# A change to a kernel

A Trainium2 kernel in raw Bass. Each change is traced through the code before it is run; then its result is given, and at the end why.

## The inputs

From the reference program:

~~~python
D_MODEL = 1024
BATCH = 1
SEQ = 1024
DEPTH = 1
RWKV_HEADS = 8
RWKV_HEAD_DIM = 64
RWKV_DIM = RWKV_HEADS * RWKV_HEAD_DIM
DECAY_LORA = 64
ICLR_LORA = 64
GATE_LORA = 128
RWKV_GN_EPS = 64e-5
FOX_HEADS = 8
FOX_HEAD_DIM = 64
FOX_DIM = FOX_HEADS * FOX_HEAD_DIM
Q_BLOCK = 128
SSM_HEADS = 16
SSM_HEAD_DIM = 64
SSM_DIM = SSM_HEADS * SSM_HEAD_DIM
SSM_GROUPS = 2
SSM_STATE = 128
CONV_WIDTH = 4
SSD_CHUNK = 128
SSM_CONV_DIM = SSM_DIM + 2 * SSM_GROUPS * SSM_STATE
NORM_EPS = 1e-5
N_BRANCHES = 3
RWKV_COLS = 3 * RWKV_DIM + DECAY_LORA + ICLR_LORA + GATE_LORA
FOX_COLS = 3 * FOX_DIM + FOX_HEADS
SSM_COLS = SSM_DIM + SSM_CONV_DIM + SSM_HEADS
GATE_COLS = N_BRANCHES * D_MODEL
OFF_FOX = RWKV_COLS
OFF_SSM = OFF_FOX + FOX_COLS
OFF_GATE = OFF_SSM + SSM_COLS
IN_COLS = OFF_GATE + GATE_COLS
N_EXPERTS = 32
N_EXPERT_GROUPS = 4
EXPERTS_PER_GROUP = N_EXPERTS // N_EXPERT_GROUPS
TOP_K = 2
D_EXPERT = 512
DISPATCH_BLOCK = 128
DEEPNORM_ALPHA = (2 * DEPTH) ** 0.25
~~~

The reference program's inputs, by name, type and shape:

~~~text
x: float32 [1, 1024, 1024]
w_in: float32 [1, 1024, 8984]
rwkv_mu: float32 [1, 1792]
rwkv_w0: float32 [1, 512]
rwkv_w_up: float32 [1, 64, 512]
rwkv_a0: float32 [1, 512]
rwkv_a_up: float32 [1, 64, 512]
rwkv_g_up: float32 [1, 128, 512]
rwkv_k_k: float32 [1, 512]
rwkv_k_a: float32 [1, 512]
rwkv_r_k: float32 [1, 512]
rwkv_gn_g: float32 [1, 512]
rwkv_gn_b: float32 [1, 512]
fox_f_bias: float32 [1, 8]
ssm_conv_w: float32 [1, 4, 1536]
ssm_conv_b: float32 [1, 1536]
ssm_dt_bias: float32 [1, 16]
ssm_a_log: float32 [1, 16]
ssm_d: float32 [1, 16]
ssm_norm_g: float32 [1, 1024]
gate_bias: float32 [1, 3, 1024]
w_br_rwkv: float32 [1, 512, 1024]
w_br_fox: float32 [1, 512, 1024]
w_br_ssm: float32 [1, 1024, 1024]
w_out: float32 [1, 1024, 1024]
ln1_g: float32 [1, 1024]
ln1_b: float32 [1, 1024]
router_w: float32 [1024, 32]
router_bias: float32 [32]
exp_w_gate: float32 [1, 32, 1024, 512]
exp_w_up: float32 [1, 32, 1024, 512]
exp_w_down: float32 [1, 32, 512, 1024]
ln2_g: float32 [1, 1024]
ln2_b: float32 [1, 1024]
~~~

## The kernel

This version passes the check below. Parts that the changes do not touch are left out, as marked.

~~~python
from contextlib import ExitStack
import numpy as np
import concourse.bass as bass
from concourse import mybir
F32 = mybir.dt.float32
F32R = mybir.dt.float32r
BF16 = mybir.dt.bfloat16
I32 = mybir.dt.int32
U32 = mybir.dt.uint32
ALU = mybir.AluOpType
ACT = mybir.ActivationFunctionType
AX = mybir.AxisListType
P = 128
D = 1024
T = 1024
KD = D // P
NT = T // P
HALF = 512
RH, HD = 8, 64
RT = RH * HD // P
FH = 8
SH, SG, SN = 16, 2, 128
ST = SH * HD // P
NCONV = 12
TAPS = 4
E, EG, EPG = 32, 4, 8
DE = 512
FF = DE // P
# ... lines 29 to 35 left out
T_R, T_K, T_V, T_WA, T_G = 0, 4, 8, 12, 13
# ... lines 37 to 78 left out
    def __init__(self, eng, sem, per_round=0):
        self.eng, self.sem, self.n, self.base, self.per_round = eng, sem, 0, 0, per_round
# ... lines 81 to 89 left out
class Space:
# ... lines 91 to 102 left out
    def sb(self, name, shape, dt=F32):
        return self.ctx.enter_context(self.nc.sbuf_tensor(f"{self.stage}_sb_{name}", shape, dt))
    def ps(self, name, shape, dt=F32):
        return self.ctx.enter_context(self.nc.psum_tensor(f"{self.stage}_ps_{name}", shape, dt))
    def sem(self, name):
        self.sems.append(self.nc.alloc_semaphore(f"{self.stage}_{name}"))
        return self.sems[-1]
# ... lines 110 to 117 left out
    m, at = (k.rwkv_mats, at - RWKV_MATS) if MATS[name] >= RWKV_MATS else (k.mats, at)
    return m[:, MATS[name] + at:MATS[name] + at + n]
def times(nc, out, lhs, rhs, start, stop):
    nc.tensor.matmul(out, lhs[0], rhs[0], start=start, stop=False)
    nc.tensor.matmul(out, lhs[0], rhs[1], start=False, stop=False)
    return nc.tensor.matmul(out, lhs[1], rhs[0], start=False, stop=stop)
# ... lines 124 to 127 left out
    for half in halves:
        at = slice(half * HALF, (half + 1) * HALF)
# ... lines 130 to 141 left out
        self.high, self.low = [k.next_high, s.sb("w_high", [P, KD, P], F32R)], [k.next_low, s.sb("w_low", [P, KD, P], F32R)]
# ... lines 143 to 165 left out
        self.high, self.low = [k.next_high, s.sb("w_high", [P, KD, P], F32R)], [k.next_low, s.sb("w_low", [P, KD, P], F32R)]
# ... lines 167 to 183 left out
        at = slice(j * self.HK, (j + 1) * self.HK)
# ... lines 185 to 193 left out
        self.high, self.low = ([t[:, b * self.HK:(b + 1) * self.HK, :] for b in range(2)] for t in (k.next_high, k.next_low))
# ... lines 195 to 209 left out
def transpose_x(nc, k):
    with Space(nc, "xt") as s:
        xs = [k.slab[:, t, :] for t in range(NT)]
        N_PS = 4
        ps = [s.ps(f"t{b}", [P, KD, P]) for b in range(N_PS)]
        w, warm = s.sb("w", [P, KD, P]), s.sb("warm", [P, 1])
        ident_in, consts_in, warmed = (s.sem(n) for n in ("ident_in", "consts_in", "warmed"))
        w_in, w_rounded, w_stood, w_ready = (s.sem(n) for n in ("w_in", "w_rounded", "w_stood", "w_ready"))
# ... lines 218 to 264 left out
def rwkv_inputs(nc, k):
    with Space(nc, "ri") as s:
# ... lines 267 to 282 left out
        (projected, lora_w, lora_a, norm_sum, bonus_sum, pairs_done, turned, v_turned) = (s.sem(n) for n in (
            "projected", "lora_w", "lora_a", "norm_sum", "bonus_sum", "pairs_done", "turned", "v_turned"))
# ... lines 285 to 296 left out
        tiles = [T_WA, T_G] + [t + i for i in range(RT) for t in (T_K, T_R)] + [T_V + i for i in range(RT)]
# ... lines 298 to 309 left out
        with s.block() as block:
# ... lines 311 to 632 left out
            def _(dve):
# ... lines 634 to 639 left out
                def mix(out, ps, t, sem):
                    stt(out[:, 1:T], flat(ps)[:, 0:T - 1], col(k, "mu", t), out[:, 1:T], ALU.mult, ALU.add).then_inc(sem, 1)
# ... lines 642 to 710 left out
def rwkv_chunks(nc, k):
    with Space(nc, "rc") as s:
# ... lines 713 to 719 left out
        x, xt = ([k.room[:, 5 + 2 * n + b, :].rearrange("p (h t) -> p h t", h=RH) for b in range(2)] for n in range(2))
# ... lines 721 to 737 left out
        def rows(m, at):
            return slice(2 * m * BLK + at * BLK, 2 * m * BLK + at * BLK + BLK)
        def side(n):
# ... lines 741 to 756 left out
        with s.block() as block:
            @block.sync
            def _(sp):
                def step(front, back):
                    if front is None:
                        return
                    c, b, early = front
# ... lines 764 to 789 left out
            def _(pe):
                mm = nc.tensor.matmul
# ... lines 792 to 805 left out
                def products(front, back, n):
                    c, b, early = front
# ... lines 808 to 820 left out
                def level(front, n):
                    c, b, early = front
# ... lines 823 to 923 left out
            def _(dve):
# ... lines 925 to 930 left out
                def step(front, back):
                    if front is not None:
                        c, b, early = front
# ... lines 934 to 960 left out
            def _(act):
                copy = nc.scalar.copy
# ... lines 963 to 975 left out
                def level(front, n):
                    c, b, early = front
# ... lines 978 to 1019 left out
def rwkv_merge(nc, k):
    with Space(nc, "ro") as s:
# ... lines 1022 to 1025 left out
        high_o, low_o = (s.sb(f"{n}_o", [P, RT, T], F32R) for n in ("high", "low"))
        w_b = s.sb("w_b", [P, RT, P])
        high_b, low_b = ([s.sb(f"{m}_b{b}", [P, RT, P], F32R) for b in range(2)] for m in ("high", "low"))
        gate = [k.room[:, KD + b, :] for b in range(2)]
        w = k.merged[:, KD - 1, :].rearrange("p (a c) -> p a c", a=KD)
        w_in, w_rounded, w_stood, w_ready = (s.sem(n) for n in ("w_in", "w_rounded", "w_stood", "w_ready"))
# ... lines 1032 to 1040 left out
        half_done, half_merged = s.sem("half_done"), s.sem("half_merged")
# ... lines 1042 to 1216 left out
DT_AT, SMALL = 32, 48
def fox_project(nc, k):
    with Space(nc, "fp") as s:
# ... lines 1220 to 1222 left out
        high_small, low_small = (s.sb(f"{n}_small", [P, KD, SMALL], F32R) for n in ("high", "low"))
        qk_high, qk_low = ([s.sb(f"qk_{n}{b}", [P, T], F32R) for b in range(2)] for n in ("high", "low"))
        c_high, c_low = (s.sb(f"c_{n}", [FH, T], F32R) for n in ("high", "low"))
        raw, ab, ln, sums = (k.room[0:SMALL, 6 + n, :] for n in range(4))
# ... lines 1227 to 1231 left out
        ps = [s.ps(f"t{b}", [P, 2, HALF]) for b in range(2)]
# ... lines 1233 to 1402 left out
def fox_attend(nc, k):
    with Space(nc, "fa") as s:
# ... lines 1405 to 1419 left out
        w_in, w_rounded, w_stood, w_ready = (s.sem(n) for n in ("w_in", "w_rounded", "w_stood", "w_ready"))
# ... lines 1421 to 1441 left out
        with s.block() as block:
# ... lines 1443 to 1461 left out
            def _(pe):
# ... lines 1463 to 1465 left out
                mm = nc.tensor.matmul
# ... lines 1467 to 1606 left out
                v.tensor_scalar(far[:, :], mat(k, "before"), NEG, None, ALU.mult).then_inc(consts, 1)
# ... lines 1608 to 1648 left out
def ssm_inputs(nc, k):
    with Space(nc, "si") as s:
# ... lines 1651 to 1654 left out
        ps = [s.ps(f"t{b}", [P, 2, HALF]) for b in range(2)]
        ps_t = s.ps("turn", [P, NT, P])
        projected, copied, convolved, silu_done, kept, turned, turn_copied = (s.sem(n) for n in (
# ... lines 1658 to 1663 left out
        def tiles(eng, body):
            with eng.Fori(0, ST // 2) as i:
                for b in range(2):
                    body(2 * i + b, b, True)
            for t in range(ST, NCONV):
                body(t, t % 2, t < n_turned)
        with s.block() as block:
# ... lines 1671 to 1682 left out
            def _(pe):
# ... lines 1684 to 1690 left out
                def body(t, b, turn, first=False):
                    pe.wait_ge(copied, t + 1)
                    w.project(nc, k, ps[b], t, b).then_inc(projected, 1)
                    if not first:
                        turn_tile(t - 1, 1 - b)
# ... lines 1696 to 1707 left out
            def _(act):
# ... lines 1709 to 1716 left out
                def body(t, b, turn):
                    copy_in(t, b)
                    act.wait_ge(convolved, t + 3)
                    act.wait_ge(kept, t + 1)
                    if turn:
                        act.wait_ge(turned, t + 1)
                    nc.scalar.activation(out[b][:, :], acc[b][:, :], ACT.Silu).then_inc(silu_done, 1)
                    if turn and isinstance(t, int):
                        act.wait_ge(turned, t + 3)
                        nc.scalar.copy(k.ssm_tok[:, :, bass.ts(t, P)], ps_t[:, :, :]).then_inc(turn_copied, 1)
# ... lines 1727 to 1756 left out
            def _(dve):
# ... lines 1758 to 1767 left out
                def body(t, b, turn):
                    link = Chain(dve, last)
                    link.base = t * 3
                    dve.wait_ge(copied, t + 3)
                    dve.wait_ge(silu_done, t + 1)
                    a = acc[b][:, :]
                    link(nc.vector.tensor_scalar(a, raw[:, 8:8 + T], tap(t, 3), col(k, "conv_b", t), ALU.mult, ALU.add))
                    for n in (2, 1):
                        link(nc.vector.scalar_tensor_tensor(a, raw[:, 5 + n:5 + n + T], tap(t, n), a, ALU.mult, ALU.add))
                    nc.vector.scalar_tensor_tensor(a, raw[:, 5:5 + T], tap(t, 0), a, ALU.mult, ALU.add
                                                   ).then_inc(convolved, 1)
# ... lines 1779 to 1796 left out
def ssm_mix(nc, k):
    PAIRS, PER = SH // 2, ST // SG
    with Space(nc, "sm") as s:
# ... lines 1800 to 1824 left out
        with s.block() as block:
            @block.sync
            def _(sp):
                def rows(h):
# ... lines 1829 to 1856 left out
            def _(pe):
                mm = nc.tensor.matmul
# ... lines 1859 to 2006 left out
            def _(dve):
# ... lines 2008 to 2026 left out
                def mask(h):
# ... lines 2028 to 2030 left out
                    v.tensor_tensor(lm[h % 2][:, :, :], lm[h % 2][:, :, :], cb[:, h // (SH // SG)], ALU.mult).then_inc(m_ready, 1)
# ... lines 2032 to 2091 left out
def merge_branch(nc, k, n, made):
    n_c, at, o = RT, n * RT, k.mixer_oT
    with Space(nc, f"mg{n}") as s:
        w_b = s.sb("w_b", [P, RT, P])
        high_b, low_b = ([s.sb(f"{m}_b{b}", [P, RT, P], F32R) for b in range(2)] for m in ("high", "low"))
# ... lines 2097 to 2101 left out
        b_in, b_rounded, b_ready, b_stood, o_rounded, o_ready = (s.sem(m) for m in (
            "b_in", "b_rounded", "b_ready", "b_stood", "o_rounded", "o_ready"))
        g_done, b_done, g_ready, merged, termed, summing, before_in, stored = (s.sem(m) for m in (
# ... lines 2105 to 2108 left out
        made_gate, made_in, rest_in = kept + [k.room[:, KD, :]], s.sem("made_in"), s.sem("rest_in")
# ... lines 2110 to 2115 left out
        def tiles(eng, body):
            for i in range(KD):
                body(i, i % 2)
        with s.block() as block:
            @block.sync
            def _(sp):
# ... lines 2122 to 2132 left out
                with sp.Fori(0, KD - 1) as i:
                    sp.wait_ge(merged, i + 3)
# ... lines 2135 to 2150 left out
            def _(pe):
                pe.sem_inc(g_done, 2)
                pe.sem_inc(b_done, 2)
                for r in range(KD // 2):
                    for b in range(2):
# ... lines 2156 to 2159 left out
                        pe.wait_ge(o_ready, n_c)
# ... lines 2161 to 2169 left out
            def _(act):
# ... lines 2171 to 2178 left out
                for c in range(n_c):
                    nc.scalar.copy(high_o[c], o[:, c, :]).then_inc(o_rounded, 1)
                act.wait_ge(b_in, 16)
                for sem, at in ((before_in, slice(0, 2)), (rest_in, slice(2, KD))):
                    act.dma_start(k.merged[:, at, :], k.merged_d[at].rearrange("i p t -> p i t")).then_inc(sem, 16)
# ... lines 2184 to 2189 left out
                act.dma_start(made_gate[-1][:, :], k.gates_d[made[-1]]).then_inc(last_in, 16)
                act.wait_ge(last_in, 16)
            @block.vector
            def _(dve):
                dve.sem_inc(termed, 2)
                dve.sem_inc(merged, 2)
                for c in range(n_c):
                    dve.wait_ge(o_rounded, c + 1)
                    nc.vector.tensor_tensor(low_o[c], o[:, c, :], high_o[c], ALU.subtract).then_inc(o_ready, 1)
                dve.wait_ge(before_in, 16)
                def term(i, b):
# ... lines 2201 to 2203 left out
                    else:
                        g = made_gate[i - n_own][:, :]
                        dve.wait_ge(made_in, 16 * (len(made) - 1))
# ... lines 2207 to 2211 left out
                    nc.vector.tensor_tensor(tile_of(k.merged, i), tile_of(k.merged, i), g, ALU.add).then_inc(merged, 1)
                    dve.wait_ge(merged, i + 3)
                    dve.sem_inc(termed, 1)
                for i in range(KD - 1):
                    term(i, i % 2)
# ... lines 2217 to 2222 stand in the diff
        term = [k.ssm_zs, k.ssm_acc]
        banks = [s.ps(f"g{b}", [P, 2, HALF]) for b in range(4)]
        ps = banks[2:] + banks[:2]
        (used, gate_kept, o_rounded, o_ready, termed, summed, before_in) = (s.sem(m) for m in (
            "used", "gate_kept", "o_rounded", "o_ready", "termed", "summed", "before_in"))
        y_gated, y_squared, squares_summed, root_done, inv_done, normed, eps_set = (s.sem(m) for m in (
            "y_gated", "y_squared", "squares_summed", "root_done", "inv_done", "normed", "eps_set"))
        PER = ST // SG
        last, eps = k.ssm[:, ST - 1, :], s.sb("eps", [P, 1])
        made_in, n_own = s.sem("made_in"), KD - len(GATES_IN_SI)
# ... lines 2233 to 2238 stand in the diff
            return p[:, :, :].rearrange("p a b -> p (a b)")
        with s.block() as block:
            @block.sync
            def _(sp):
                w.start(sp)
# ... lines 2244 to 2251 stand in the diff
            def _(pool):
                for t in range(1, n_own + KD):
                    w.cut(pool, t, t % 2)
            @block.tensor
            def _(pe):
                pe.sem_inc(used, 2)
                for t in range(n_own):
# ... lines 2259 to 2262 left out
                    if t == n_own - 1:
                        pe.wait_ge(w.ready, t + 2)
                        for half in range(2):
                            m = project_parts(nc, ps[t % 4], (w.high[t % 2], w.low[t % 2]), (k.x_high, k.x_low), (half,))
# ... lines 2267 to 2271 left out
                    if t == 0:
                        pe.wait_ge(y_squared, 1)
                        for half in range(2):
                            at = slice(half * HALF, (half + 1) * HALF)
# ... lines 2276 to 2278 left out
                for i in range(KD):
# ... lines 2280 to 2285 left out
                    for half in range(2):
                        q = slice(half * HALF, (half + 1) * HALF)
                        for c in range(ST):
                            if i == 0:
                                pe.wait_ge(o_ready, half * ST + c + 1)
                            last = times(nc, ps[t % 4][:, half, :], (w.high[t % 2][:, c, :], w.low[t % 2][:, c, :]),
                                         (k.x_high[:, c, q], k.x_low[:, c, q]), c == 0, c == ST - 1)
                        if i == KD - 1 and half == 0:
                            last.then_inc(half_done, 1)
                    last.then_inc(used, 1)
            @block.scalar
            def _(act):
                act.dma_start(k.merged[:, :, :], k.merged_d.rearrange("i p t -> p i t")).then_inc(before_in, 16)
# ... lines 2299 to 2309 left out
                for i in range(n_own):
# ... lines 2311 to 2313 left out
                    if i == n_own - 2:
                        act.wait_ge(half_left, 1)
                        act.wait_ge(normed, PER)
                        for half in range(2):
                            if half == 1:
# ... lines 2319 to 2324 stand in the diff
                nc.vector.scalar_tensor_tensor(last, last, col(k, "ssm_d", ST - 1), flat(k.last_y), ALU.mult, ALU.add).then_inc(taken, 1)
                dve.wait_ge(taken, 1)
                nc.vector.tensor_tensor(last[:, P:T], last[:, P:T], k.last_grow[:, P:T], ALU.add).then_inc(grow_added, 1)
# ... lines 2328 to 2332 left out
                for t in range(PER, ST):
                    nc.vector.scalar_tensor_tensor(k.ssm[:, t, :], k.ssm[:, t, :], col(k, "norm_g", t), k.ssm_acc[:, :],
                                                   ALU.mult, ALU.mult).then_inc(normed, 1)
                dve.wait_ge(normed, PER)
                for half in range(2):
                    for c in range(ST):
                        dve.wait_ge(o_rounded, half * ST + c + 1)
                        nc.vector.tensor_tensor(k.x_low[:, c, tokens[half]], k.ssm[:, c, tokens[half]],
                                                k.x_high[:, c, tokens[half]], ALU.subtract).then_inc(o_ready, 1)
                dve.wait_ge(before_in, 16)
                for i in range(KD - 1):
# ... lines 2344 to 2348 left out
                    dve.wait_ge(used, n_own + i + 3)
                    if i >= 2:
                        dve.wait_ge(summed, i - 1)
                    nc.vector.tensor_tensor(term[b][:, :], gates[i], flat(ps[(n_own + i) % 4]), ALU.mult).then_inc(termed, 1)
                    dve.wait_ge(termed, i + 1)
                    nc.vector.tensor_tensor(k.merged[:, i, :], k.merged[:, i, :], term[b][:, :], ALU.add).then_inc(summed, 1)
                i, b = KD - 1, (KD - 1) % 2
                dve.wait_ge(made_in, 16 * len(GATES_IN_SI))
                dve.wait_ge(summed, i - 1)
                for half, ready in ((0, (half_done, 1)), (1, (used, n_own + KD + 2))):
                    at = tokens[half]
                    dve.wait_ge(*ready)
                    nc.vector.tensor_tensor(term[b][:, at], gates[i][:, at], ps[(n_own + i) % 4][:, half, :], ALU.mult
# ... lines 2362 to 2367 stand in the diff
    v = nc.vector
    link(v.bn_stats(stats[:, 0, :], r[:, 0:HALF]))
    v.bn_stats(stats[:, 1, :], r[:, HALF:D]).then_inc(halves, 1)
# ... lines 2371 to 2373 left out
    link(v.scalar_tensor_tensor(r[:, :], r[:, :], mv[:, 0:1], ln[:, 0, :], ALU.subtract, ALU.mult))
    wait_root()
    link(v.reciprocal(sd[:, :], sd[:, :]))
    return v.scalar_tensor_tensor(out, r[:, :], sd[:, :], ln[:, 1, :], ALU.mult, ALU.add)
def choose_experts(nc, k, link, bias, grids, rows, lo, hi):
# ... lines 2379 to 2381 left out
    best, first, score, g1 = (t[:, 0:n_t * EG] for t in rows)
# ... lines 2383 to 2403 left out
    link(ts(eq, eq, 1.0, -NEG, ALU.subtract, ALU.mult))
    link(tt(cand, cand, eq, ALU.add))
    first_of_max(cand, idx_of, n_t, E, oh1, g1[:, 0:n_t], cand)
# ... lines 2407 to 2421 stand in the diff
        rows = [s.sb(n, [P, NT * EG]) for n in ("best", "first", "score", "g1")]
        picks, IDLE_PRODUCTS = s.sem("picks"), 18
        ps = [s.ps(f"t{b}", [P, 2, HALF]) for b in range(2)]
        ps_t = s.ps("turn", [P, KD, P])
# ... lines 2426 to 2432 stand in the diff
             "ln_in", "router_in", "projected", "mixed", "aggregated", "root_done", "x1_ready", "turned",
             "turn_copied", "logits_done", "logits_copied", "aff_ready", "eps_set", "last",
# ... lines 2435 to 2451 stand in the diff
                sp.dma_start(b_r[:, :], k.router_b.partition_broadcast(P)).then_inc(router_in, 16)
                def load(t, b):
                    sp.dma_start(r[b][:, :], x_rows[bass.ds(t, 1)].rearrange("a p d -> (a p) d")).then_inc(x_in[b], 16)
                def store(t, b):
                    sp.wait_ge(x1_ready, t + 3)
                    sp.dma_start(x1_rows[bass.ds(t, 1)].rearrange("a p d -> (a p) d"), x1[b][:, :]).then_inc(stored[b], 16)
                load(0, 0)
                load(1, 1)
                with sp.Fori(0, NT // 2 - 1) as i:
# ... lines 2461 to 2466 left out
                    sp.wait_ge(stored[b], 16 + 8 * NT)
            @block.gpsimd
            def _(pool):
# ... lines 2470 to 2476 stand in the diff
                pe.sem_inc(projected, 2)
                def mix(t, b, halves=(0, 1)):
                    if halves[0] == 0:
# ... lines 2480 to 2493 stand in the diff
                    for c in range(KD):
                        m = nc.tensor.transpose(ps_t[:, c, :], x1[b][:, c * P:(c + 1) * P], mat(k, "ident"))
                    m.then_inc(turned, 1)
                def logits(t, b):
                    pe.wait_ge(turn_copied, t + 3)
                    pe.wait_ge(logits_copied, t + 1)
# ... lines 2500 to 2506 stand in the diff
                with pe.Fori(1, NT // 2 - 1) as i:
                    for b in range(2):
                        mix(2 * i + b, b)
                        turn(2 * i + b - 1, 1 - b)
                        logits(2 * i + b - 2, b)
                mix(NT - 2, 0)
# ... lines 2513 to 2515 left out
                mix(NT - 1, 1, (0,))
                turn(NT - 2, 0)
                mix(NT - 1, 1, (1,))
# ... lines 2519 to 2525 stand in the diff
            def _(act):
                act.sem_inc(turn_copied, 2)
# ... lines 2528 to 2537 stand in the diff
                def out_of_psum(t, b):
                    act.wait_ge(turned, t + 3)
                    act.wait_ge(logits_done, t + 1)
                    nc.scalar.copy(xt[b][:, :, :], ps_t[:, :, :]).then_inc(turn_copied, 1)
                def keep_logits(t, b):
                    act.wait_ge(logits_done, t + 3)
                    nc.scalar.copy(k.aff[:, bass.ds(t, 1), :].rearrange("p a e -> p (a e)"), ps_l[b][:, 0:E]
# ... lines 2545 to 2551 left out
                with act.Fori(1, NT // 2 - 1) as i:
# ... lines 2553 to 2574 left out
            def _(dve):
# ... lines 2576 to 2579 left out
                dve.sem_inc(turned, 2)
                def rest(t, b):
                    dve.wait_ge(high_ready, t + 1)
# ... lines 2583 to 2593 stand in the diff
                    link = Chain(dve, last)
                    link.base = t * 3
                    dve.wait_ge(x_in[b], (t - b) * 8 + 16)
                    dve.wait_ge(projected, t + 3)
# ... lines 2598 to 2602 left out
                    layer_norm(nc, dve, link, r[b], x1[b][:, :], ln, mv, stats, sd, halves, stood, (aggregated, 1, t + 1),
                               lambda: dve.wait_ge(root_done, t + 1)).then_inc(x1_ready, 1)
                with dve.Fori(0, NT // 2 - 1) as i:
                    for b in range(2):
                        norm(2 * i + b, b)
                        rest(2 * i + b + 2, b)
# ... lines 2609 to 2614 left out
                choose_experts(nc, k, picking, b_r, grids, rows, 0, NT - 2)
# ... lines 2616 to 2619 left out
def route(nc, k):
    with Space(nc, "rt") as s:
# ... lines 2622 to 2626 left out
        before = s.sb("before", [P, NT + 1, E])
# ... lines 2628 to 2630 left out
        block_expert, rows = s.sb("block_expert", [P, 16]), s.sb("rows", [P, 16])
# ... lines 2632 to 2640 left out
        (last, picked, counted, ranked, listed, slots_done, high_done, done, cleared) = (s.sem(n) for n in (
            "last", "picked", "counted", "ranked", "listed", "slots_done", "high_done", "done", "cleared"))
        with s.block() as block:
            @block.vector
            def _(dve):
# ... lines 2646 to 2696 left out
                v.scalar_tensor_tensor(k.slot_token[:, :], listed_rows, float(UNUSED), fold[:, :], ALU.add, ALU.add).then_inc(done, 1)
                ts(k.slot_row[:, :], listed_rows, float(UNUSED), None, ALU.add).then_inc(done, 1)
                dve.wait_ge(done, 2)
            @block.tensor
            def _(pe):
                mm = nc.tensor.matmul
                pe.wait_ge(picked, 2)
                mm(ps_count[:, 0:E], mat(k, "ones"), before[:, NT, :], start=True, stop=True).then_inc(counted, 1)
                mm(ps_rank[:, :, :], mat(k, "before"), both[:, :, :], start=True, stop=False)
                mm(ps_rank[:, :, :], mat(k, "ones"), before[:, 0:NT, :], start=False, stop=True).then_inc(ranked, 1)
# ... lines 2707 to 2720 left out
            def _(act):
# ... lines 2722 to 2724 left out
                for part in range(2):
                    for h in range(2):
                        act.wait_ge(k.landing[part][h], 16)
                        nc.scalar.copy(part_half(k.high[part], h), part_half(k.landed[part], h)).then_inc(high_done, 1)
# ... lines 2729 to 2733 left out
def load_expert(eng, k, e, part, h, to=None):
    to = part if to is None else to
# ... lines 2736 to 2738 left out
def experts(nc, k):
    with Space(nc, "ex") as s:
        high, low = k.high, [s.sb(f"low{n}", [P, KD * DE], F32R) for n in range(3)]
        xb = k.xb
        gate, h = s.sb("gate", [P, DE]), s.sb("h", [P, DE])
        xt, ht = ([s.sb(f"{n}{i}", [P, c, P], F32R) for i in range(2)] for n, c in (("xt", KD), ("ht", FF)))
# ... lines 2745 to 2748 left out
        high_ready, low_ready = ([s.sem(f"{n}{i}") for i in range(3)] for n in ("high_ready", "low_ready"))
# ... lines 2750 to 2760 left out
        def pairs(eng, body, lo=0, hi=E // 2, first=0):
# ... lines 2762 to 2764 left out
        with s.block() as block:
            @block.sync
            def _(sp):
                def load(e, part):
                    for h in range(2):
                        sp.wait_ge(low_ready[part], 2 * e - 1 + h)
# ... lines 2771 to 2777 left out
                for h in range(2):
                    sp.wait_ge(low_ready[0], 2 * E - 1 + h)
                    load_expert(sp, k, E - 1, 2, h, LAST_DOWN)
                for n, to in enumerate(X1_LANDED):
                    sp.wait_ge(low_ready[to], 2 * (E, E - 1)[n])
# ... lines 2783 to 2786 left out
                sp.wait_ge(low_ready[LAST_DOWN], 2 * E + 2)
                for n, row in ((0, k.ln2[0:1, :]), (1, k.ln2[1:2, :])):
                    sp.dma_start(k.landed[LAST_DOWN][:, n * D:(n + 1) * D], row.partition_broadcast(P)).then_inc(k.x1_in[2], 16)
# ... lines 2790 to 2819 left out
            def _(pe):
# ... lines 2821 to 2832 left out
                def gate_up(e, b):
                    pe.wait_ge(x_low_ready, e + 2)
                    for part, ps, read in ((0, ps_g, silu_done), (1, ps_u, h_ready)):
                        pe.wait_ge(read, e + 1)
                        for c in range(KD):
                            if c % (KD // 2) == 0:
                                pe.wait_ge(low_ready[part], 2 * e + 1 + c // (KD // 2))
# ... lines 2840 to 2862 left out
                def body(e, b):
                    gate_up(e, b)
                    turn_x(e + 1, 1 - b)
                    down(e - 1, 1 - b)
                    turn_h(e, b)
# ... lines 2868 to 2885 left out
            def _(act):
# ... lines 2887 to 2920 left out
                def body(e, b):
                    silu(e)
                    high_w(e + 1, 1 - b, 0)
                    high_x(e + 1)
                    high_w(e + 1, 1 - b, 1)
                    keep_y(e - 1, 1 - b)
                    high_w(e, b, 2)
                    high_h(e)
# ... lines 2929 to 2939 left out
            def _(dve):
# ... lines 2941 to 2985 left out
                def body(e, b):
                    low_w(e + 1, 1 - b, 0)
                    times_up(e)
                    low_x(e + 1)
                    low_w(e + 1, 1 - b, 1)
                    low_w(e, b, 2)
                    low_h(e)
# ... lines 2993 to 2996 left out
                nc.vector.tensor_tensor(last_ht[1], ps_h[:, :, :], last_ht[0], ALU.subtract).then_inc(last_h_ready, 1)
# ... lines 2998 to 3000 left out
def overflow_experts(nc, k):
    with Space(nc, "ov") as s:
        w_g, w_u, w_d = s.sb("w_g", [P, KD, DE]), s.sb("w_u", [P, KD, DE]), s.sb("w_d", [P, FF, D])
        xb, idx, row, w_idx = k.xb[0], s.sb("idx", [P, 1], U32), s.sb("row", [P, 1], U32), s.sb("w_idx", [P, 1], U32)
        xt, gate, h, ht = s.sb("xt", [P, KD, P]), s.sb("gate", [P, DE]), s.sb("h", [P, DE]), s.sb("ht", [P, FF, P])
# ... lines 3006 to 3012 left out
        rows = [w.rearrange("e (p k) f -> (e p) (k f)", p=P) for w in (k.exp_gate, k.exp_up, k.exp_down)]
# ... lines 3014 to 3024 left out
        with s.block() as block:
            @block.gpsimd
            def _(pool):
                def body(j):
                    nc.gpsimd.tensor_copy(idx[:, :], k.slot_token[:, bass.ds(j + E, 1)]).then_inc(idx_ready, 1)
                    nc.gpsimd.tensor_copy(row[:, :], k.slot_row[:, bass.ds(j + E, 1)]).then_inc(idx_ready, 1)
                    nc.gpsimd.tensor_copy(w_idx[:, :], k.over_rows[:, bass.ds(j, 1)]).then_inc(idx_ready, 1)
                    wait_apart(pool, idx_ready, 3 * j + 3, idx_stood)
                    pool.indirect_dma_start(xb[:, :], None, k.x1_d, bass.IndirectOffsetOnAxis(ap=idx[:, :], axis=0),
                                            bounds_check=T - 1, oob_is_err=False).then_inc(loaded, 16)
                    for w, src in ((w_g, rows[0]), (w_u, rows[1]), (w_d, rows[2])):
                        pool.indirect_dma_start(w[:, :, :].rearrange("p k f -> p (k f)"), None, src,
                                                bass.IndirectOffsetOnAxis(ap=w_idx[:, :], axis=0)).then_inc(loaded, 16)
                    wait_apart(pool, y_kept, j + 1, idx_stood)
                    pool.indirect_dma_start(k.y_rows, bass.IndirectOffsetOnAxis(ap=row[:, :], axis=0), y[:, :], None,
                                            bounds_check=2 * T - 1, oob_is_err=False).then_inc(stored, 16)
                    pool.wait_ge(stored, 16 * j + 16)
                blocks(pool, body)
            @block.tensor
            def _(pe):
                mm = nc.tensor.matmul
                def body(j):
                    pe.wait_ge(loaded, 64 * j + 64)
                    for c in range(KD):
                        m = nc.tensor.transpose(ps_x[:, c, :], xb[:, c::KD], mat(k, "ident"))
                    m.then_inc(x_turned, 1)
                    pe.wait_ge(x_copied, j + 1)
                    for w, ps in ((w_g, ps_g), (w_u, ps_u)):
                        for c in range(KD):
                            m = mm(ps[:, :], xt[:, c, :], w[:, c, :], start=(c == 0), stop=(c == KD - 1))
                        m.then_inc(gu_done, 1)
                    pe.wait_ge(h_ready, j + 1)
                    for c in range(FF):
                        m = nc.tensor.transpose(ps_h[:, c, :], h[:, c::FF], mat(k, "ident"))
                    m.then_inc(h_turned, 1)
                    pe.wait_ge(h_copied, j + 1)
                    for half in range(2):
                        for c in range(FF):
                            m = mm(ps_y[:, half, :], ht[:, c, :], w_d[:, c, half * HALF:(half + 1) * HALF], start=(c == 0),
                                   stop=(c == FF - 1))
                    m.then_inc(d_done, 1)
                blocks(pe, body)
            @block.scalar
            def _(act):
                def body(j):
                    act.wait_ge(x_turned, j + 1)
                    nc.scalar.copy(xt[:, :, :], ps_x[:, :, :]).then_inc(x_copied, 1)
                    act.wait_ge(gu_done, 2 * j + 1)
                    nc.scalar.activation(gate[:, :], ps_g[:, :], ACT.Silu).then_inc(silu_done, 1)
                blocks(act, body)
            @block.vector
            def _(dve):
                def body(j):
                    dve.wait_ge(silu_done, j + 1)
                    dve.wait_ge(gu_done, 2 * j + 2)
                    nc.vector.tensor_tensor(h[:, :], gate[:, :], ps_u[:, :], ALU.mult).then_inc(h_ready, 1)
                    dve.wait_ge(h_turned, j + 1)
                    nc.vector.tensor_copy(ht[:, :, :], ps_h[:, :, :]).then_inc(h_copied, 1)
                    dve.wait_ge(d_done, j + 1)
                    nc.vector.tensor_copy(y[:, :], ps_y[:, :, :].rearrange("p a b -> p (a b)")).then_inc(y_kept, 1)
                blocks(dve, body)
def combine(nc, k):
    with Space(nc, "cb") as s:
        x1 = [k.landed[n][:, :].rearrange("p (t d) -> p t d", d=D) for n in X1_LANDED]
        ln = k.landed[LAST_DOWN][:, :].rearrange("p (t d) -> p t d", d=D)
# ... lines 3090 to 3094 left out
        ps = [s.ps(f"t{b}", [P, 2, HALF]) for b in range(2)]
# ... lines 3096 to 3101 left out
        with s.block() as block:
# ... lines 3103 to 3152 left out
            def _(dve):
                v = nc.vector
                v.memset(eps[:, :], LN_EPS).then_inc(eps_set, 1)
                def join(t):
# ... lines 3157 to 3164 left out
                    v.tensor_scalar(less[b][:, :], total[b][:, :], -1.0 / D, None, ALU.mult).then_inc(mean_ready, 1)
# ... lines 3166 to 3190 left out
        self.f_bias, self.dt_bias, self.a_log, self.w_br, self.w_out = (
            a["f_bias"], a["dt_bias"], a["a_log"], a["w_br"], a["w_out"])
# ... lines 3193 to 3196 left out
def trunk(nc, aps, stages=None):
    k = Trunk(aps)
    Space.held = []
    with ExitStack() as ctx:
        def sb(name, shape, dt=F32):
            return ctx.enter_context(nc.sbuf_tensor(name, shape, dt))
# ... lines 3203 to 3210 left out
        early = ctx.enter_context(ExitStack())
        room = early.enter_context(nc.sbuf_tensor("room", [P, NCONV - SG, T], F32))
# ... lines 3213 to 3220 left out
        k.ssm_c = scratch("ssm_c", (2, SH, T))
        k.merged_d = scratch("merged_d", (KD, P, T))
        k.x1_d = scratch("x1_d", (T, D))
        k.y_rows = scratch("y_rows", (2 * T, D))
        def run(*every):
            for stage in every:
                if stages is None or stage.__name__ in stages:
                    stage(nc, k)
        with ExitStack() as mixers:
            def mixer_sb(name, shape, dt=F32):
                return mixers.enter_context(nc.sbuf_tensor(name, shape, dt))
            k.mixer_oT = k.rwkv_oT = k.fox_oT = mixer_sb("mixer_oT", [P, RT, T])[:, :, :]
            k.room = room
            k.bonus, k.gate_in = room[:, 0:RT, :], room[:, RT, :]
            k.x_high, k.x_low = mixer_sb("x_high", [P, KD, T], F32R), mixer_sb("x_low", [P, KD, T], F32R)
            k.next_high, k.next_low = (mixer_sb(n, [P, KD, P], F32R) for n in ("next_high", "next_low"))
            with ExitStack() as rwkv:
                k.gate_out = rwkv.enter_context(nc.semaphore("gate_out"))
                k.slab, k.rwkv_mats, k.decays = (rwkv.enter_context(nc.sbuf_tensor(n, shape, F32)) for n, shape in (
                    ("slab", [P, KD, T]), ("rwkv_mats", [P, N_MATS - RWKV_MATS]),
# ... lines 3241 to 3248 stand in the diff
            run(fox_project, fox_attend, merge_fox)
            k.ssm = mixer_sb("ssm", [P, NCONV, T])
            k.ssm_tok = room[:, :, :].rearrange("p a t -> p (a t)").rearrange("p (c d) -> p c d", c=NT)
            with ExitStack() as gating:
                k.ps_z = gating.enter_context(nc.psum_tensor("sm_ps_z", [P, 2, HALF], F32))
# ... lines 3254 to 3261 stand in the diff
            k.landed = [landing.enter_context(nc.sbuf_tensor(f"landed{n}", [P, KD * DE], F32)) for n in range(3)]
            k.high = [landing.enter_context(nc.sbuf_tensor(f"high{n}", [P, KD * DE], F32R)) for n in range(3)]
            k.landing = [[landing.enter_context(nc.semaphore(f"landing{n}{h}")) for h in range(2)] for n in range(3)]
            k.x1_in = [landing.enter_context(nc.semaphore(f"x1_in{n}")) for n in range(3)]
            run(route, experts, overflow_experts, combine)
def lay_out(inputs):
    a = {n: np.asarray(v) for n, v in inputs.items()}
    w_in = a["w_in"][0]
    fox, ssm = 1792, 1792 + 1544
    gate = ssm + 2576
    main = np.concatenate([w_in[:, :fox], w_in[:, fox:fox + 1024], w_in[:, ssm:ssm + 1024 + 1536], w_in[:, gate:]], axis=1)
    def tiles(w):
        kk, n = w.shape
        return np.ascontiguousarray(w.reshape(kk // P, P, n // P, P).transpose(2, 1, 0, 3))
    def rows(w):
# ... lines 3277 to 3314 left out
~~~

## The check

Each version is built for the chip and then run in the instruction-level simulator with its race detector on. The run must end, and the outputs must be finite and agree with the reference within bounds. A version can fail by a data race, a semaphore race, a deadlock, NaN or inf, wrong values, a read of memory that it has not written, or a refusal by the build. The simulator fills memory that was never written with NaN and refuses most reads of bytes that still belong to an earlier tile.

## Change 1, to the kernel above

~~~diff
--- before.py
+++ after.py
@@ -2217,6 +2217,13 @@
                 dve.wait_ge(merged, KD + 1)
 def merge_fox(nc, k):
     merge_branch(nc, k, 1, GATES_AHEAD)
+def out_raw(k, n):
+    return k.ssm[:, 2 * n:2 * n + 2, :].rearrange("p d (h c) -> p (d h) c", c=HALF)
+def out_quarter(t, n):
+    rows, side = 4 * (n % 2), HALF * (n // 2)
+    return t[:, rows:rows + 4, side:side + HALF]
+def out_row(t, d, half):
+    return t[:, 2 * (d % 4) + half, HALF * (d // 4):HALF * (d // 4) + HALF]
 def merge_ssm(nc, k):
     gates = [k.mixer_oT[:, c, :] for c in range(RT)] + [k.ssm[:, ST + c, :] for c in range(NCONV - ST)]
     with Space(nc, "mg2") as s:
@@ -2233,6 +2240,7 @@
         half_left = s.sem("half_left")
         silu_done, taken, grow_added = s.sem("silu_done"), s.sem("taken"), s.sem("grow_added")
         half_done, last_termed, last_summed = s.sem("half_done"), s.sem("last_termed"), s.sem("last_summed")
+        quarter_rounded, quarter_ready = s.sem("quarter_rounded"), s.sem("quarter_ready")
         w = SplitWeights(s, used, k)
         tokens = [slice(half * HALF, (half + 1) * HALF) for half in range(2)]
         def flat(p):
@@ -2244,8 +2252,10 @@
                 for i in range(1, n_own):
                     w.load(sp, k, i, T_GATE + 2 * KD + i)
                 for i in range(KD):
-                    if i == KD - 2:
-                        sp.dma_start(k.w_out_first, k.w_out[:, 0:2, :]).then_inc(k.w_out_in, 16)
+                    if i == 3:
+                        sp.wait_ge(o_ready, 2 * ST)
+                        for n in range(KD // 2):
+                            sp.dma_start(k.ssm[:, 2 * n:2 * n + 2, :], k.w_out[:, 2 * n:2 * n + 2, :]).then_inc(k.w_out_in[n], 16)
                     sp.wait_ge(w.ready, n_own + i + 1)
                     sp.dma_start(w.full[:, :, :], k.w_br[i, :, 2 * RT:2 * RT + ST, :]).then_inc(w.loaded, 16)
             @block.gpsimd
@@ -2319,6 +2329,11 @@
                                 act.wait_ge(used, n_own + 2)
                             for c in range(ST):
                                 nc.scalar.copy(k.x_high[:, c, tokens[half]], k.ssm[:, c, tokens[half]]).then_inc(o_rounded, 1)
+                act.wait_ge(half_done, 1)
+                for n in range(2):
+                    act.wait_ge(k.w_out_in[n], 16)
+                    nc.scalar.copy(out_quarter(k.x_high, n), out_raw(k, n)).then_inc(quarter_rounded, 1)
+                act.wait_ge(quarter_rounded, 2)
             @block.vector
             def _(dve):
                 nc.vector.memset(eps[:, :], NORM_EPS).then_inc(eps_set, 1)
@@ -2362,6 +2377,11 @@
                                             ).then_inc(last_termed, 1)
                     dve.wait_ge(last_termed, half + 1)
                     nc.vector.tensor_tensor(k.merged[:, i, at], k.merged[:, i, at], term[b][:, at], ALU.add).then_inc(last_summed, 1)
+                    if half == 0:
+                        dve.wait_ge(quarter_rounded, 1)
+                        nc.vector.tensor_tensor(out_quarter(k.x_low, 0), out_raw(k, 0), out_quarter(k.x_high, 0), ALU.subtract
+                                                ).then_inc(quarter_ready, 1)
+                dve.wait_ge(quarter_ready, 1)
                 dve.wait_ge(summed, KD - 1)
                 dve.wait_ge(last_summed, 2)
 def layer_norm(nc, dve, link, r, out, ln, mv, stats, sd, halves, stood, aggregated, wait_root):
@@ -2407,15 +2427,13 @@
     first_of_max(cand, idx_of, n_t, E, oh2, g1[:, 0:n_t])
 def out_project(nc, k):
     with Space(nc, "op") as s:
-        w = s.sb("w", [P, KD - 2, D])
-        w_parts = [k.w_out_first] + [w[:, 2 * n:2 * n + 2, :] for n in range(KD // 2 - 1)]
-        w_high, w_low = (s.sb(n, [P, KD, D], F32R) for n in ("w_high", "w_low"))
-        high, low = ([s.sb(f"{n}{b}", [P, KD, P], F32R) for b in range(2)] for n in ("high", "low"))
-        r = [s.sb(f"r{b}", [P, D]) for b in range(2)]
-        x1 = [s.sb(f"x1{b}", [P, D]) for b in range(2)]
-        ln = s.sb("ln", [P, 2, D])
+        LAST = KD // 2 - 1
+        w_high, w_low = k.x_high, k.x_low
+        high, low = [k.next_high, s.sb("high1", [P, KD, P], F32R)], [k.next_low, s.sb("low1", [P, KD, P], F32R)]
+        r, x1 = ([k.mixer_oT[:, 2 * n + b, :] for b in range(2)] for n in range(2))
+        ln = k.ssm[:, ST:ST + 2, :]
         w_r, b_r = s.sb("w_r", [P, KD, E]), s.sb("b_r", [P, E])
-        xt = [s.sb(f"xt{b}", [P, KD, P]) for b in range(2)]
+        xt = [k.ssm[:, ST + 2 + b, :].rearrange("p (c t) -> p c t", t=P) for b in range(2)]
         stats, mv, sd, eps = s.sb("stats", [P, 2, 6]), s.sb("mv", [P, 2]), s.sb("sd", [P, 1]), s.sb("eps", [P, 1])
         warm, table_in = s.sb("warm", [P, 1]), s.sem("table_in")
         grids = [s.sb(n, [P, NT, E]) for n in ("idx_of", "cand", "eq")]
@@ -2426,7 +2444,7 @@
         ps_l = [s.ps(f"l{b}", [P, HALF]) for b in range(2)]
         x_in = [s.sem(f"x_in{b}") for b in range(2)]
         stored = [s.sem(f"stored{b}") for b in range(2)]
-        w_in = [k.w_out_in] + [s.sem(f"w_in{n}") for n in range(1, KD // 2)]
+        first_high, first_low = s.sem("first_high"), s.sem("first_low")
         w_rounded, w_ready, high_ready, low_ready = (s.sem(n) for n in ("w_rounded", "w_ready", "high_ready", "low_ready"))
         (ln_in, router_in, projected, mixed, aggregated, root_done, x1_ready, turned, turn_copied,
          logits_done, logits_copied, aff_ready, eps_set, last, halves, stood) = (s.sem(n) for n in (
@@ -2435,17 +2453,11 @@
              "halves", "stood"))
         x_rows = k.x.rearrange("a (n p) d -> (a n) p d", p=P)
         x1_rows = k.x1_d.rearrange("(n p) d -> n p d", p=P)
-        def tiles(eng, body):
-            with eng.Fori(0, NT // 2) as i:
-                for b in range(2):
-                    body(2 * i + b, b)
         with s.block() as block:
             @block.sync
             def _(sp):
                 for b in range(2):
                     sp.sem_inc(stored[b], 16)
-                for n in range(1, KD // 2):
-                    sp.dma_start(w_parts[n], k.w_out[:, 2 * n:2 * n + 2, :]).then_inc(w_in[n], 16)
                 for n in range(2):
                     sp.dma_start(ln[:, n, :], k.ln1[n:n + 1, :].partition_broadcast(P)).then_inc(ln_in, 16)
                 sp.dma_start(w_r[:, :, :], k.router_w).then_inc(router_in, 16)
@@ -2470,7 +2482,13 @@
                 def round_off(t, b):
                     pool.wait_ge(projected, t + 1)
                     nc.gpsimd.tensor_copy(high[b][:, :, :], k.merged[:, :, bass.ts(t, P)]).then_inc(high_ready, 1)
-                tiles(pool, round_off)
+                pool.wait_ge(projected, 1)
+                nc.gpsimd.tensor_copy(high[0][:, 0:KD // 2, :], k.merged[:, 0:KD // 2, 0:P]).then_inc(first_high, 1)
+                nc.gpsimd.tensor_copy(high[0][:, KD // 2:, :], k.merged[:, KD // 2:, 0:P]).then_inc(high_ready, 1)
+                round_off(1, 1)
+                with pool.Fori(1, NT // 2) as i:
+                    for b in range(2):
+                        round_off(2 * i + b, b)
             @block.tensor
             def _(pe):
                 mm = nc.tensor.matmul
@@ -2480,14 +2498,23 @@
                         pe.wait_ge(low_ready, t + 1)
                         pe.wait_ge(mixed, t + 1)
                     for h in halves:
-                        at = slice(h * HALF, (h + 1) * HALF)
                         for d in range(KD):
-                            if isinstance(t, int) and t == 0 and h == 0 and d % 2 == 0:
-                                pe.wait_ge(w_ready, d // 2 + 1)
                             m = times(nc, ps[b][:, h, :], (high[b][:, d, :], low[b][:, d, :]),
-                                      (w_high[:, d, at], w_low[:, d, at]), d == 0, d == KD - 1)
+                                      (out_row(w_high, d, h), out_row(w_low, d, h)), d == 0, d == KD - 1)
                     if halves[-1] == 1:
                         m.then_inc(projected, 1)
+                def first_mix():
+                    for d in range(KD):
+                        if d == 0:
+                            pe.wait_ge(first_low, 1)
+                        if d == KD // 2:
+                            pe.wait_ge(low_ready, 1)
+                        if d >= 2 and d % 2 == 0:
+                            pe.wait_ge(w_ready, d // 2)
+                        for h in range(2):
+                            m = times(nc, ps[0][:, h, :], (high[0][:, d, :], low[0][:, d, :]),
+                                      (out_row(w_high, d, h), out_row(w_low, d, h)), d == 0, d == KD - 1)
+                    m.then_inc(projected, 1)
                 def turn(t, b):
                     pe.wait_ge(x1_ready, t + 3)
                     pe.wait_ge(turn_copied, t + 2)
@@ -2500,7 +2527,7 @@
                     for c in range(KD):
                         m = mm(ps_l[b][:, 0:E], xt[b][:, c, :], w_r[:, c, :], start=(c == 0), stop=(c == KD - 1))
                     m.then_inc(logits_done, 1)
-                mix(0, 0)
+                first_mix()
                 mix(1, 1)
                 turn(0, 0)
                 pe.wait_ge(router_in, 32)
@@ -2519,7 +2546,7 @@
                 logits(NT - 2, 0)
                 pe.wait_ge(mixed, NT + 1)
                 for n in range(IDLE_PRODUCTS):
-                    mm(ps[0][:, n % 2, :], high[1][:, n % KD, :], w_high[:, n % KD, 0:HALF], start=True, stop=True)
+                    mm(ps[0][:, n % 2, :], high[1][:, n % KD, :], out_row(w_high, n % KD, 0), start=True, stop=True)
                 turn(NT - 1, 1)
                 logits(NT - 1, 1)
             @block.scalar
@@ -2528,10 +2555,9 @@
                 act.sem_inc(logits_copied, 2)
                 act.sem_inc(logits_done, 2)
                 act.wait_ge(eps_set, 1)
-                for n in range(KD // 2):
-                    at = slice(2 * n, 2 * n + 2)
-                    act.wait_ge(w_in[n], 16)
-                    nc.scalar.copy(w_high[:, at, :], w_parts[n]).then_inc(w_rounded, 1)
+                for n in (LAST - 1, LAST):
+                    act.wait_ge(k.w_out_in[n], 16)
+                    nc.scalar.copy(out_quarter(w_high, n), out_raw(k, n)).then_inc(w_rounded, 1)
                 def root(t):
                     act.wait_ge(aggregated, t + 1)
                     nc.scalar.activation(sd[:, :], mv[:, 1:2], ACT.Sqrt, bias=eps[:, :]).then_inc(root_done, 1)
@@ -2583,11 +2609,13 @@
                     dve.wait_ge(projected, t + 1)
                     v.tensor_tensor(low[b][:, :, :], k.merged[:, :, bass.ts(t, P)], high[b][:, :, :], ALU.subtract
                                     ).then_inc(low_ready, 1)
-                rest(0, 0)
-                for n in range(KD // 2):
-                    at = slice(2 * n, 2 * n + 2)
-                    dve.wait_ge(w_rounded, n + 1)
-                    v.tensor_tensor(w_low[:, at, :], w_parts[n], w_high[:, at, :], ALU.subtract).then_inc(w_ready, 1)
+                for part, made, done in ((slice(0, KD // 2), first_high, first_low), (slice(KD // 2, KD), high_ready, low_ready)):
+                    dve.wait_ge(made, 1)
+                    v.tensor_tensor(low[0][:, part, :], k.merged[:, part, 0:P], high[0][:, part, :], ALU.subtract).then_inc(done, 1)
+                for n in range(1, LAST + 1):
+                    if n >= 2:
+                        dve.wait_ge(w_rounded, n - 1)
+                    v.tensor_tensor(out_quarter(w_low, n), out_raw(k, n), out_quarter(w_high, n), ALU.subtract).then_inc(w_ready, 1)
                 rest(1, 1)
                 dve.wait_ge(ln_in, 32)
                 def norm(t, b):
@@ -3241,8 +3269,8 @@
                     ("decays", [P, RT, NT])))
                 run(transpose_x, rwkv_inputs, rwkv_chunks)
             k.merged_out = early.enter_context(nc.semaphore("merged_out"))
-            k.merged, k.w_out_first = room[:, 0:KD, :], room[:, KD:KD + 2, :]
-            k.w_out_in = early.enter_context(nc.semaphore("w_out_in"))
+            k.merged = room[:, 0:KD, :]
+            k.w_out_in = [early.enter_context(nc.semaphore(f"w_out_in{n}")) for n in range(KD // 2)]
             run(rwkv_merge)
             k.dt_tok, k.cums_tok, k.dec, k.end = (mixer_sb(n, [P, NT, SH]) for n in ("dt_tok", "cums_tok", "dec", "end"))
             k.fox_v = room[:, 0:4, :].rearrange("p a (b c) -> p (a b) c", c=FH * HD)
@@ -3254,8 +3282,7 @@
                 run(ssm_inputs)
                 k.ssm_zs, k.ssm_acc = (mixer_sb(n, [P, T]) for n in ("ssm_zs", "ssm_acc"))
                 run(ssm_mix)
-            run(merge_ssm)
-        run(out_project)
+            run(merge_ssm, out_project)
         early.close()
         with ExitStack() as landing:
             k.xb = [landing.enter_context(nc.sbuf_tensor(f"xb{n}", [P, D], F32)) for n in range(2)]
~~~

### Trace

1. The diff, hunk by hunk.
 - Three helpers map `w_out` pieces: `out_raw` (a pair of `k.ssm` rows), `out_quarter` and `out_row` (places in a [P, 8, 1024] tile).
 - merge_ssm gains `quarter_rounded` and `quarter_ready`.
 - SP: the `w_out` prefetch moves from i = 6 to i = 3, behind `o_ready`, into `k.ssm[:, 0:8]`, with four `w_out_in`.
 - ACT: a tail copies quarters 0 and 1 into `k.x_high`.
 - DVE: quarter 0 goes to `k.x_low` between the last two halves.
 - out_project: weights become `k.x_high`/`k.x_low`; `high[0]`/`low[0]` become `next_high`/`next_low`; `r`, `x1`, `ln`, `xt` move into `mixer_oT` and `k.ssm[:, 8:12]`. `w_in`, `w_parts`, `tiles` go; `first_high`, `first_low` come.
 - Pool, PE, ACT and DVE get a split start and a `first_mix`.
 - trunk: `w_out_first` goes, `w_out_in` is a list, out_project runs inside `mixers`.

2. Index maps. `out_raw(k, n)` merges d (step 1024) and h (step 512) of `k.ssm[:, 2n:2n+2, :]`: one step of 512, shape [P, 4, 512]. `out_quarter`: n=0 is rows 0-3, columns 0-511; n=1 rows 4-7, columns 0-511; n=2 rows 0-3, columns 512-1023; n=3 rows 4-7, columns 512-1023. `out_row` for d=1, half 1 is row 3, column 0, raw row (d=1, h=1) of n=0: index 3. d=5, half 0 is row 2, column 512; quarter 2 puts (d=5, h=0) at index 2. d=7, half 1 is row 7, column 512; quarter 3 puts it at 4+3. The maps agree, and all shapes are 4 × 512.

3. Prefetch into `k.ssm[:, 0:8]`. Can it overwrite normalized outputs still being read? The late readers are `nc.scalar.copy(k.x_high[:, c, ...], k.ssm[...])` on ACT and the DVE subtract ending in `.then_inc(o_ready, 1)`. DVE waits `o_rounded, half * ST + c + 1` before each subtract, so `o_ready` = 16 = `2 * ST` implies 16 ACT copies and 16 subtracts have finished. Norm writes precede these through `normed`. The gates use `k.ssm[:, ST + c]`, rows 8-11, outside the DMA. The y-squared producers are partly left out; the printed PE wait on `y_squared` sits at t = 0, ahead of the norm. No overlap appears in the printed lines.

4. Does the SP wait at i = 3 close a cycle? `o_ready` = 16 needs ACT's half 1, which waits `used, n_own + 2`, that is, all `n_own` gate products with the initial 2. Those weights were loaded before the loop over i. Nothing on that path needs weight `n_own + 3`. No cycle; weights 3 to 7 only arrive later.

5. ACT's tail. `act.wait_ge(half_done, 1)` stands after the loop over `n_own`. `half_done` is raised by the final matmul of half 0 at i = 7. After it PE reads only `q` = 512-1023 of `x_high` and `x_low`. Quarters 0 and 1 lie in columns 0-511, so these are byte-disjoint although row-interleaved. The Trainium skill says matmuls start and complete in program order, so earlier half-0 reads are finished as well. DVE's reads of `x_high` ended before `o_ready`, which PE waited for. ACT then waits `w_out_in[n]` for the full 16.

6. DVE's insertion. At half 0 DVE has already waited `half_done`, then waits `quarter_rounded, 1`. ACT reaches that from `half_done` and a DMA issued back at i = 3; it needs nothing later from DVE. DVE writes `x_low` columns 0-511, rows 0-3, while PE reads columns 512 up. Half 1 then waits `used, n_own + KD + 2`, reached by PE independently. `quarter_ready` is waited at 1 and `quarter_rounded` at 2, so both tails finish. Quarter 1's low part is not made here; step 8 must find it.

7. Stage boundary. Does anything carry DVE's and PE's merge_ssm accesses over to out_project's first accesses? Pool reads `k.merged` after only `projected, 1`, which PE gives at once, and the DVE that wrote `k.merged` belongs to the other stage. That read was present in the kernel that ran clean under the race detector, so the block end must order engines. The merge_ssm DVE ends on `last_summed, 2`, after `used` covered every PE read of `x_high`, `x_low` and the weights. `r`/`x1`, `ln` and `xt` overlay `gates`; every gate read is covered by `summed` and `last_termed`. The DMA pieces 2 and 3 may still be in flight, but their semaphores live in `early`, and only rows 4-7 of `k.ssm` receive them.

8. out_project weights. ACT: n = 2, 3 wait `k.w_out_in[n]` and raise `w_rounded` to 1, 2. DVE: n = 1 has no wait; its raw data and high part were awaited by ACT in merge_ssm (`w_out_in[1]`, `quarter_rounded, 2`). n = 2 waits `w_rounded, 1`, n = 3 waits 2. `w_ready` becomes 1, 2, 3. `first_mix`: d = 2 waits 1, d = 4 waits 2, d = 6 waits 3; d = 0, 1 use quarter 0, complete before the stage. Each quarter is written under its name before its first read.

9. First activation tile. Pool: `first_high` = 1, then `high_ready` = 1; `round_off(1, 1)` gives 2; the Fori from 1 to 3 gives tiles 2 to 7, total 8. DVE: `first_low` = 1 on chunks 0-3, then `low_ready` = 1 on 4-7, then `rest(1, 1)` gives 2. PE waits `first_low` at d = 0 and `low_ready` at d = 4. `mix(1, 1)` waits `low_ready, 2`. The dropped `mixed, 1` wait guarded only the fresh `ps[0]`; the counts of later waits do not move. `projected` goes 2 to 3 by `first_mix`, as DVE's `projected, t + 3` at t = 0 expects.

10. PSUM in `first_mix`. Groups for h = 0 and h = 1 are open together. `ps[0][:, h, :]` is 512 fp32, one bank each, and the Trainium skill confines the clearing by a first matmul to the 2 KiB bank of its output. Each bank starts at d = 0 and stops at d = 7. Banks held: 2 × 2 + 2 + 2 = 8, with `ps_z` closed by `gating`.

11. Operands. ACT and DVE write F32R SBUF from F32 SBUF, Pool touches SBUF only, matmul moving slices are contiguous 512. `r` and `x1` are [P, 1024], `xt` is [P, 8, 128], `ln` [P, 2, 1024]. The idle products use `out_row` of 512 columns, all written.

12. Space. out_project's printed own tensors: 4096 + 4096 + 1024 + 128 + 3072 + 512 + 68 small bytes = 12,996, beside the mixers. merge_ssm holds `w_high`, `w_low` and `w.full` at 4096 each plus 4: 12,292. Growth over it is 704 bytes. The full total cannot be formed; persistent allocations are left out. The printed indexing in ssm_mix uses `lm` and `cb`, but where they lie is left out. A small unknown remains, as for three extra semaphores.

13. The riskiest new access is ACT's write to `x_high` columns 0-511 while PE still multiplies half 1; `act.wait_ge(half_done, 1)` and the column split close it. The unseen space total is the remaining risk. No fault was found, so the version is forecast to pass.

Verdict before the run: it passes the check (chance of passing: 82 in 100).

### Result

The version passed the check. It also gave the right result on a Trainium2 chip.

## Why change 1 passed

A near version read memory that it had not written, or went out of bounds:

~~~text
RuntimeError: Attempt to read data for sbuf tensor op_sb_w_high0 (id: 153) accessed memory that's potentially conflicting with
  - ssm (line 3266, 
~~~

From that version to this one (the hunks that bear on the fault; 12 others are left out):

~~~diff
--- before.py
+++ after.py
@@ -2234,9 +2241,7 @@
         silu_done, taken, grow_added = s.sem("silu_done"), s.sem("taken"), s.sem("grow_added")
         half_done, last_termed, last_summed = s.sem("half_done"), s.sem("last_termed"), s.sem("last_summed")
+        quarter_rounded, quarter_ready = s.sem("quarter_rounded"), s.sem("quarter_ready")
         w = SplitWeights(s, used, k)
         tokens = [slice(half * HALF, (half + 1) * HALF) for half in range(2)]
-        w_raw = [k.w_out_first, k.ssm[:, 4:6, :]]
-        w_high, w_low = ([k.ssm[:, a:a + 2, :].bitcast(F32R) for a in at] for at in ((0, 6), (2, 4)))
-        quarter_rounded, quarter_ready = s.sem("quarter_rounded"), s.sem("quarter_ready")
         def flat(p):
             return p[:, :, :].rearrange("p a b -> p (a b)")
@@ -2427,15 +2429,10 @@
     with Space(nc, "op") as s:
         LAST = KD // 2 - 1
-        def quarter(name):
-            return s.sb(name, [P, 2, D], F32R)
-        r, x1 = ([s.sb(f"{n}{b}", [P, D]) for b in range(2)] for n in ("r", "x1"))
-        w_high2, w_low2, w_high3, w_low3 = (quarter(n) for n in ("w_high2", "w_low2", "w_high3", "w_low3"))
-        high, low = ([s.sb(f"{n}{b}", [P, KD, P], F32R) for b in range(2)] for n in ("high", "low"))
-        w_last, ln = s.sb("w_last", [P, 2, D]), s.sb("ln", [P, 2, D])
-        xt = [s.sb(f"xt{b}", [P, KD, P]) for b in range(2)]
-        w_r, b_r, _ = s.sb("w_r", [P, KD, E]), s.sb("b_r", [P, E]), s.sb("up_to_ssm", [P, 4 * NT * SH - KD * E - E])
-        w_high0, w_low0, w_low1, w_high1 = (quarter(n) for n in ("w_high0", "w_low0", "w_low1", "w_high1"))
-        w_high, w_low = [w_high0, w_high1, w_high2, w_high3], [w_low0, w_low1, w_low2, w_low3]
-        w_raw = [None, None, k.w_out_first, w_last[:, :, :]]
+        w_high, w_low = k.x_high, k.x_low
+        high, low = [k.next_high, s.sb("high1", [P, KD, P], F32R)], [k.next_low, s.sb("low1", [P, KD, P], F32R)]
+        r, x1 = ([k.mixer_oT[:, 2 * n + b, :] for b in range(2)] for n in range(2))
+        ln = k.ssm[:, ST:ST + 2, :]
+        w_r, b_r = s.sb("w_r", [P, KD, E]), s.sb("b_r", [P, E])
+        xt = [k.ssm[:, ST + 2 + b, :].rearrange("p (c t) -> p c t", t=P) for b in range(2)]
         stats, mv, sd, eps = s.sb("stats", [P, 2, 6]), s.sb("mv", [P, 2]), s.sb("sd", [P, 1]), s.sb("eps", [P, 1])
         warm, table_in = s.sb("warm", [P, 1]), s.sem("table_in")
@@ -2516,11 +2510,9 @@
                         if d == KD // 2:
                             pe.wait_ge(low_ready, 1)
-                            pe.wait_ge(w_ready, 1)
-                        if d == 2 * LAST:
-                            pe.wait_ge(w_ready, 2)
+                        if d >= 2 and d % 2 == 0:
+                            pe.wait_ge(w_ready, d // 2)
                         for h in range(2):
-                            at = slice(h * HALF, (h + 1) * HALF)
                             m = times(nc, ps[0][:, h, :], (high[0][:, d, :], low[0][:, d, :]),
-                                      (w_high[d // 2][:, d % 2, at], w_low[d // 2][:, d % 2, at]), d == 0, d == KD - 1)
+                                      (out_row(w_high, d, h), out_row(w_low, d, h)), d == 0, d == KD - 1)
                     m.then_inc(projected, 1)
                 def turn(t, b):
@@ -3290,6 +3283,5 @@
                 k.ssm_zs, k.ssm_acc = (mixer_sb(n, [P, T]) for n in ("ssm_zs", "ssm_acc"))
                 run(ssm_mix)
-            run(merge_ssm)
-        run(out_project)
+            run(merge_ssm, out_project)
         early.close()
         with ExitStack() as landing:
~~~

The easiest place to break is the handover of quarter 0 of `w_out` and the high part of quarter 1, made in merge_ssm and multiplied in out_project. `first_mix` reads quarter 0 there with no weight wait. It holds because `w_high, w_low = k.x_high, k.x_low` keeps one allocation and one name on both sides, and `run(merge_ssm, out_project)` keeps out_project inside `mixers`.

The near version wrote the early quarters as `k.ssm[:, a:a + 2, :].bitcast(F32R)`, let `mixers` close, then allocated `w_high0, w_low0, w_low1, w_high1` after a filler named `up_to_ssm`, so that they would fall on the same bytes. Its `w_raw` holds `None` for quarters 0 and 1, and its first mix waits on no `w_ready` before d = 4, so no printed out_project line writes those four. The message names `op_sb_w_high0` and `ssm`: the bytes still belong to the earlier tensor. The reader is likely the first matmul of `first_mix`; the message does not name it. The deciding rule is the check's: most reads of bytes that still belong to an earlier tile are refused. The message shows it applied.

The other risk is filling `x_high` while PE still uses it. `act.wait_ge(half_done, 1)` comes after the last half-0 product, and quarters 0 and 1 occupy columns 0-511 while half 1 reads 512-1023. The Trainium skill states that matmuls complete in program order. Raw rows 0-7 of `k.ssm` are refilled only after `sp.wait_ge(o_ready, 2 * ST)`, that is 16.

The trace in hindsight. Step 12 undercounts the semaphores: three is the growth of `w_out_in` alone, and with `quarter_rounded` and `quarter_ready` five more are live while merge_ssm runs. Steps 5 and 8 decided it: the column split behind `half_done`, and every quarter written under its name before its first read. Step 8 is the one that separates this version from the near one. Recounted: 16 for `o_ready`, 8 PSUM banks, `w_ready` 1 to 3, and 12,996 bytes of printed out_project tensors. Step 12 rests on left-out lines: the size of `w.full` is inferred from its load, and the full SBUF total was not formed. The pass settles that the space and the semaphores suffice. Step 7 inferred the ordering at the block end from the earlier kernel's clean run; that code is left out. Step 9 took the dropped `mixed` wait as guarding only the fresh `ps[0]`; its initial count is left out, and the pass bears it out.

To carry over. When a change prepares data in one stage for the next, check that the reader uses the same allocation as the writer; most reads through a new tensor placed on the old bytes, with nothing written through it first, are refused even if the addresses coincide.
